# Row-to-column numbering of the sums, two-dimensional load patterns, and merged output stores in a row-sum kernel

A Trainium2 kernel in Tile, reviewed for correctness before it was run.

## The reference

~~~python
import numpy as np
def setup_inputs():
    batch, seq, dim = 32, 512, 1024
    return {
        "x": np.random.randn(batch, seq, dim).astype(np.float32),
    }
def reference(x: np.ndarray) -> np.ndarray:
    return np.sum(x, axis=-1).astype(np.float32)
import numpy as _np_drawn
_drawn = setup_inputs
def setup_inputs():
    _np_drawn.random.seed(184264718)
    return _drawn()
~~~

## The kernel before

This version passed the check below.

~~~python
import copy
from contextlib import ExitStack
import concourse.bass as bass
import concourse.tile as tile
from concourse import bass_utils, mybir
from concourse._compat import with_exitstack
def issue_first_load_at_entry(nc):
    main, *rest = nc.main_func.blocks
    SP = mybir.EngineType.SP
    for block in rest:
        insts = list(block.instructions)
        at = next(
            (k for k, i in enumerate(insts) if isinstance(i, mybir.InstDMACopy) and i.engine == SP),
            None,
        )
        if at is None:
            continue
        load = insts.pop(at)
        assert not load.sync_info.on_wait
        block.instructions = insts
        entry = list(main.instructions)
        k = next(k for k, i in enumerate(entry) if isinstance(i, mybir.InstDrain) and i.engine == SP)
        main.instructions = entry[:k] + [load] + entry[k:]
        return
def order_waits(nc):
    def with_first(inst, names):
        waits = sorted(
            inst.sync_info.on_wait, key=lambda w: not (w.ant_name or "").startswith(names)
        )
        info = mybir.SyncInfo(on_wait=waits, on_update=inst.sync_info.on_update)
        return copy.replace(inst, sync_info=info)
    SP = mybir.EngineType.SP
    for block in nc.main_func.blocks:
        insts = list(block.instructions)
        for k, inst in enumerate(insts):
            if inst.sync_info is None or len(inst.sync_info.on_wait) < 2:
                continue
            if isinstance(inst, (mybir.InstActivation, mybir.InstCustomDveAnt)):
                insts[k] = with_first(inst, "DMA")
            elif isinstance(inst, mybir.InstDMACopy) and inst.engine == SP:
                insts[k] = with_first(inst, "DVE")
        block.instructions = insts
def wait_for_the_store_at_the_clear(nc):
    end = nc.main_func.blocks[-1]
    insts = list(end.instructions)
    stored = [
        i.sync_info.on_update[0].ant_name
        for b in nc.main_func.blocks
        for i in b.instructions
        if isinstance(i, mybir.InstDMACopy) and i.engine == mybir.EngineType.SP
    ][-1]
    at = next(
        k
        for k, i in enumerate(insts)
        if isinstance(i, mybir.InstDrain) and i.engine == mybir.EngineType.SP
    )
    info = insts[at].sync_info
    (wait,) = [w for w in info.on_wait if w.ant_name == stored]
    rest = [w for w in info.on_wait if w.ant_name != stored]
    insts[at] = copy.replace(
        insts[at], sync_info=mybir.SyncInfo(on_wait=rest, on_update=info.on_update)
    )
    clear = next(
        k
        for k, i in enumerate(insts)
        if i.engine == mybir.EngineType.Pool and isinstance(i, mybir.InstISA)
    )
    info = insts[clear].sync_info
    assert info is None or not (info.on_wait or info.on_update)
    insts[clear] = copy.replace(
        insts[clear], sync_info=mybir.SyncInfo(on_wait=[wait], on_update=[])
    )
    at = next(
        k
        for k in range(clear + 1, len(insts))
        if insts[k].engine == mybir.EngineType.Pool and isinstance(insts[k], mybir.InstEventSemaphore)
    )
    assert insts[at].sync_info.on_wait and "gather" in insts[at].sync_info.on_wait[0].ant_name
    met = insts.pop(at)
    insts.insert(clear, met)
    end.instructions = insts
@with_exitstack
def kernel_body(
    ctx: ExitStack,
    tc: tile.TileContext,
    x: bass.AP,
    out: bass.AP,
):
    nc = tc.nc
    nc.at_finalize(issue_first_load_at_entry)
    nc.at_finalize(order_waits)
    nc.at_finalize(wait_for_the_store_at_the_clear)
    fp32 = mybir.dt.float32
    P = 128
    batch, seq, dim = x.shape
    rows = batch * seq
    J = rows // P
    BIG = 16
    LONG = J - BIG
    rows_in = x.flatten_outer_dims()
    rows_out = out.rearrange("b s -> (b s)")
    x_a = rows_in[: P * BIG].rearrange("(p j) d -> p j d", p=P)
    x_b = rows_in[P * BIG :].rearrange("(p j) d -> p j d", p=P)
    out_a = rows_out[: P * BIG].rearrange("(p j) -> p j", p=P)
    out_b = rows_out[P * BIG :].rearrange("(p j) -> p j", p=P)
    def rows_from(j, n):
        return x_b[:, j : j + n, :] if j < LONG else x_a[:, j - LONG : j - LONG + n, :]
    last = 0
    FIRST = 7
    pieces = (560, 464)
    LINE = 64
    with (
        tc.tile_pool(name="small", bufs=1) as smallpool,
        tc.tile_pool(name="in", bufs=3) as inpool,
        tc.tile_pool(name="unread", bufs=4, space=bass.MemoryType.PSUM) as upool,
        tc.tile_pool(name="stage", bufs=1) as stpool,
        tc.manual_schedule(),
    ):
        seed = smallpool.tile([P, LINE // 2], fp32)
        sums = stpool.tile([P, J], fp32)
        def vec(dst, src):
            return nc.vector.tensor_reduce(
                out=dst, in_=src, axis=mybir.AxisListType.X, op=mybir.AluOpType.add
            )
        def hold(inst, until, reason):
            tc.add_manual_dep(
                inst.ins,
                until.ins.name,
                mybir.DependencyInfo(mybir.DependencyClass.Sync, mybir.DependencyReason.DATA),
                reason=reason,
            )
        def halves(dst, src):
            n = src.shape[-1] // 2
            return nc.vector.tensor_tensor_reduce(
                out=src[:, :n],
                in0=src[:, :n],
                in1=src[:, n:],
                scale=1.0,
                scalar=0.0,
                op0=mybir.AluOpType.add,
                op1=mybir.AluOpType.add,
                accum_out=dst,
            )
        def act(dst, src, n):
            unread = upool.tile([P, dim], fp32)
            nc.scalar.activation(
                out=unread[:, :n],
                in_=src,
                func=mybir.ActivationFunctionType.Copy,
                accum_out=dst,
            )
        sums_of = []
        def rows(t, a, n, j, n_act, pairs=False):
            nv = n - n_act
            block = t[:, a * dim : (a + n) * dim].rearrange("p (n d) -> p n d", d=dim)
            load = nc.sync.dma_start(out=block, in_=rows_from(j, n))
            if pairs:
                for q in range(nv):
                    sums_of.append(halves(sums[:, j + q : j + q + 1], block[:, q, :]))
            else:
                sums_of.append(vec(sums[:, j : j + nv], block[:, :nv, :]))
            for q in range(nv, n):
                act(sums[:, j + q : j + q + 1], block[:, q, :], dim)
            return load
        def store(eng, dst, j0, j1):
            return eng.dma_start(out=dst, in_=sums[:, j0:j1])
        nc.vector.memset(seed[:, :1], 0.0)
        unread = upool.tile([P, dim], fp32)
        ready = nc.scalar.activation(
            out=unread[:, :1], in_=seed[:, :1], func=mybir.ActivationFunctionType.Copy
        )
        j = last
        t = inpool.tile([P, BIG * dim + LINE], fp32)
        rows(t, 0, FIRST, j, 0)
        first = sums_of[-1]
        wholes = [LONG, *range(BIG, LONG, BIG)]
        for k, at in enumerate(wholes):
            t = inpool.tile([P, BIG * dim + LINE], fp32)
            if k < len(wholes) - 1:
                load = rows(t, 0, BIG, at, 0)
            else:
                rows(t, 0, BIG, at, 7, pairs=True)
            if k == 0:
                hold(load, ready, "no second load while the first one's descriptors are made")
            if k == 1:
                hold(load, first, "no descriptors of later loads while the first ones start")
        t = inpool.tile([P, BIG * dim + LINE], fp32)
        rows(t, FIRST, 6, j + FIRST, 2, pairs=True)
        two = rows(t, FIRST + 6, 2, j + FIRST + 6, 1, pairs=True)
        a = BIG - 1
        j += a
        c, width = pieces
        whole = t[:, a * dim + c : BIG * dim + 2]
        nc.vector.memset(whole[:, width + 1 :], 0.0)
        part = t[:, a * dim : a * dim + c]
        nc.sync.dma_start(out=part, in_=rows_from(j, 1)[:, 0, :c])
        nc.sync.dma_start(out=whole[:, :width], in_=rows_from(j, 1)[:, 0, c:])
        late = "its packets come behind those of the loads"
        hold(store(nc.scalar, out_b[:, BIG:], BIG, LONG), two, late)
        hold(store(nc.scalar, out_a, LONG, J), two, late)
        halves(whole[:, width : width + 1], part)
        halves(sums[:, j : j + 1], whole)
        store(nc.sync, out_b[:, :BIG], 0, BIG)
_INS = ['x']
_OUTS = [((32, 512), 'float32')]
def kernel(**inputs):
    import numpy as _np
    import concourse.bacc as _bacc
    import concourse.tile as _tile
    from concourse import mybir as _mybir
    from concourse.bass_utils import run_bass_kernel_spmd as _run
    nc = _bacc.Bacc("TRN2", target_bir_lowering=False, num_devices=1)
    arrays, args = {}, []
    for name in _INS:
        a = _np.ascontiguousarray(inputs[name])
        if a.dtype.kind in "iu":
            a = a.astype(_np.int64)
        arrays[f"in_{name}_dram"] = a
        args.append(nc.dram_tensor(f"in_{name}_dram", a.shape, _mybir.dt.from_np(a.dtype), kind="ExternalInput").ap())
    for i, (shape, dtype) in enumerate(_OUTS):
        dt = _mybir.dt.from_np(_np.dtype(dtype))
        args.append(nc.dram_tensor(f"out_{i}_dram", shape, dt, kind="ExternalOutput").ap())
    with _tile.TileContext(nc) as tc:
        kernel_body(tc, *args)
    r = _run(nc, [arrays], core_ids=[0])
    got = tuple(r.results[0][f"out_{i}_dram"] for i in range(len(_OUTS)))
    return got[0]
~~~

## The change

The change gives the sums one order: columns 0 to 15 hold the first 2048 rows, and columns 16 to 127 hold the other 14336. Each block is viewed as one flat run per partition, so every load becomes a two-dimensional copy with a long contiguous row. The far block's results can then leave in a single store from the ScalarE queue, where two were needed before. The near block's results leave last, from the SP queue.

~~~diff
--- before.py
+++ after.py
@@ -95,17 +95,19 @@
     batch, seq, dim = x.shape
     rows = batch * seq
     J = rows // P
     BIG = 16
-    LONG = J - BIG
     rows_in = x.flatten_outer_dims()
     rows_out = out.rearrange("b s -> (b s)")
-    x_a = rows_in[: P * BIG].rearrange("(p j) d -> p j d", p=P)
-    x_b = rows_in[P * BIG :].rearrange("(p j) d -> p j d", p=P)
-    out_a = rows_out[: P * BIG].rearrange("(p j) -> p j", p=P)
-    out_b = rows_out[P * BIG :].rearrange("(p j) -> p j", p=P)
+    near = rows_in[: P * BIG].rearrange("(p j) d -> p (j d)", p=P)
+    far = rows_in[P * BIG :].rearrange("(p j) d -> p (j d)", p=P)
+    out_near = rows_out[: P * BIG].rearrange("(p j) -> p j", p=P)
+    out_far = rows_out[P * BIG :].rearrange("(p j) -> p j", p=P)
+    def cols_from(j, c, n):
+        at = j * dim + c
+        return near[:, at : at + n] if j < BIG else far[:, at - BIG * dim : at - BIG * dim + n]
     def rows_from(j, n):
-        return x_b[:, j : j + n, :] if j < LONG else x_a[:, j - LONG : j - LONG + n, :]
+        return cols_from(j, 0, n * dim)
     last = 0
     FIRST = 7
     pieces = (560, 464)
     LINE = 64
@@ -152,9 +154,9 @@
         sums_of = []
         def rows(t, a, n, j, n_act, pairs=False):
             nv = n - n_act
             block = t[:, a * dim : (a + n) * dim].rearrange("p (n d) -> p n d", d=dim)
-            load = nc.sync.dma_start(out=block, in_=rows_from(j, n))
+            load = nc.sync.dma_start(out=t[:, a * dim : (a + n) * dim], in_=rows_from(j, n))
             if pairs:
                 for q in range(nv):
                     sums_of.append(halves(sums[:, j + q : j + q + 1], block[:, q, :]))
             else:
@@ -172,9 +174,9 @@
         j = last
         t = inpool.tile([P, BIG * dim + LINE], fp32)
         rows(t, 0, FIRST, j, 0)
         first = sums_of[-1]
-        wholes = [LONG, *range(BIG, LONG, BIG)]
+        wholes = range(BIG, J, BIG)
         for k, at in enumerate(wholes):
             t = inpool.tile([P, BIG * dim + LINE], fp32)
             if k < len(wholes) - 1:
                 load = rows(t, 0, BIG, at, 0)
@@ -192,16 +194,15 @@
         c, width = pieces
         whole = t[:, a * dim + c : BIG * dim + 2]
         nc.vector.memset(whole[:, width + 1 :], 0.0)
         part = t[:, a * dim : a * dim + c]
-        nc.sync.dma_start(out=part, in_=rows_from(j, 1)[:, 0, :c])
-        nc.sync.dma_start(out=whole[:, :width], in_=rows_from(j, 1)[:, 0, c:])
+        nc.sync.dma_start(out=part, in_=cols_from(j, 0, c))
+        nc.sync.dma_start(out=whole[:, :width], in_=cols_from(j, c, width))
         late = "its packets come behind those of the loads"
-        hold(store(nc.scalar, out_b[:, BIG:], BIG, LONG), two, late)
-        hold(store(nc.scalar, out_a, LONG, J), two, late)
+        hold(store(nc.scalar, out_far, BIG, J), two, late)
         halves(whole[:, width : width + 1], part)
         halves(sums[:, j : j + 1], whole)
-        store(nc.sync, out_b[:, :BIG], 0, BIG)
+        store(nc.sync, out_near, 0, BIG)
 _INS = ['x']
 _OUTS = [((32, 512), 'float32')]
 def kernel(**inputs):
     import numpy as _np
~~~

## The check

The check is the build for the chip, then a run in the instruction-level simulator with its race detector on. The run must end, and the outputs must be finite and agree with the reference within bounds. The ways it can end:

A. it passes
B. a data race: two accesses to the same memory (SBUF, PSUM or DRAM) that nothing orders, a PSUM bank conflict among them
C. a semaphore race: a wait that different increments can meet, or an increment or clear that is not ordered with a wait and can change what the wait sees
D. deadlock or hang: instructions wait on each other for ever, whether the build finds the cycle, the simulator stops, or the run times out
E. NaN or inf turns up in an output or on the way
F. wrong values: finite, but they differ from the reference by more than the check allows
G. a read of memory that was never written or still holds another tile's data, or an access out of bounds
H. the build refuses the kernel: no space, an operand or instruction that the hardware rules do not allow, or a check of the builder such as low-precision accumulation
I. the chip stops the program with an error

## The review, before the run

**Index map (the main edit).** `rows` is 16384, `J` is 128 and `BIG` is 16. `near` is [128, 16384] and `far` is [128, 114688].
- `cols_from` subtracts `BIG * dim` for `j >= 16`. `wholes = range(BIG, J, BIG)` gives 16, 32, …, 112, which is seven trips, as before.
- The last trip reads `far[:, 98304:114688]`, exactly to the end.
- No load crosses the near/far boundary. Near loads cover rows 0–6, 7–12, 13–14 and 15.
- For row 15, `cols_from(15, 0, 560)` and `cols_from(15, 560, 464)` read 15360–15919 and 15920–16383.
- Column `j` of `sums` is near row `16p + j`, or far row `112p + j - 16`. `out_near` takes 0:16 and `out_far` takes 16:128 with the same `(p j)` split. All 128 columns are stored once.

**Stale names.** `LONG`, `x_a`, `x_b`, `out_a` and `out_b` have no remaining use. `len(wholes)` works on a range.

**Shapes.** `t[:, a * dim : (a + n) * dim]` covers the same bytes as `block`, which the reductions still read. Grouping `(j d)` merges steps 1024 and 1, so it is one legal run.

**Descriptor size.** A whole load has 16384 fp32 per partition, which is exactly 64 KiB. The Trainium skill's DMA page treats rows longer than 64 KiB as the ones to be cut. Even if this one were cut, 16384 divides evenly, so the count stays far below 65,535 per engine. The outer dim is 128 on both sides.

**Far store against its writers.** Columns 16–111 come from `vec`. Columns 112–120 come from `halves`, and 121–127 from seven activations. The former `out_b[:, BIG:]` store also depended on DVE, ACT and `two`, so no new kind of wait appears. The merged store is still traced after all its writers.

**Near store.** Columns 0–6, 7–10, 13 and 15 come from DVE; columns 11, 12 and 14 come from ACT. This is unchanged, and the DRAM regions of the two stores are disjoint.

**Input slots.** Nine tiles rotate over three slots of 65,792 bytes, about 193 KiB per partition, as before. Tile orders each reuse behind the readers of the old tile. The two `hold` calls on loads still fall on trips 0 and 1.

**PSUM.** The `unread` tiles take two banks each across four buffers, which is eight banks, unchanged.

**Uninitialised reads.** `whole` has 466 columns. 464 are loaded, column 464 is written by `accum_out`, and column 465 by the memset. Tile 0 reads only its seven loaded rows. The last tile reads only rows 7–15 and the tail.

**Semaphores.** There are now 14 hardware DMAs, where there were 15. If the eight lanes are taken in turn, the final store moves from lane 6 to lane 5, shared with the sixth load. DVE consumed that load before the store's DVE wait could be met, so the two increments are ordered. The ACT store keeps lane 4, whose earlier load is also consumed by then.

**Finalize passes.** `stored` looks up the last SP copy's semaphore by name, so the lane shift follows automatically. All eight lanes are still used, so `(wait,) = ...` should match once. The SP drain keeps the ACT store's wait; the Pool clear gets the SP store's wait. The first SP load still has no wait, so `assert not load.sync_info.on_wait` holds.

**Numerics.** All sums stay fp32. Only which rows take the `pairs` and ACT paths changes.

The place deserving least trust is the exact 64 KiB row in `load = nc.sync.dma_start(...)`, followed by the finalize passes that rely on lane names.

A 87%, B 2%, C 3%, D 1%, E 0.5%, F 2%, G 1%, H 3%, I 0.5%

Forecast: A

## The result

The version passed the check. It also gave the right result on a Trainium2 chip.

## Which parts matter

Each of these was run through the same check:

- the change without its part at lines 156 to 156 (from `load = nc.sync.dma_start(out=block, in_=rows_from(j, n))`) of the kernel before: passed the check

## Why

The version passes, and it also gave the right result on a chip. Most of what follows is reasoning from the code; the passing runs agree with it but do not isolate each place.

**Index map.** `cols_from` selects `near` for `j < BIG`, otherwise `far` at `at - BIG * dim`. `wholes = range(BIG, J, BIG)` gives 16, 32, 48, 64, 80, 96 and 112, which is seven trips. The last reads `far` columns 98304 to 114688, exactly its width. Without the subtraction that read would be 114688 to 131072, wholly outside `far`, and earlier trips would read rows 16 places too far on (not run).

**Output map.** Column `j` of `sums` now means near row `16p + j` for `j < 16` and far row `112p + j - 16` otherwise. The two stores use the same split: `store(nc.scalar, out_far, BIG, J)` and `store(nc.sync, out_near, 0, BIG)`. The loads and stores had to move together. Had the stores kept the old columns, with the near block at 112 to 127, the outputs would be finite and misplaced (not run).

**The changed order of `wholes`.** The block that takes `pairs=True` and seven activations now starts at column 112 instead of 96. Columns 112 to 120 come from `halves` and 121 to 127 from ScalarE. Every row is still summed once, in fp32.

**The load pattern.** A full load is 16384 fp32 per partition, or 65,536 bytes. With the flat `in_=rows_from(j, n)` kept and the destination left as the three-dimensional `block`, the kernel also passed. The new destination slice is therefore not needed for the check; both forms name the same bytes of `t`. That run keeps the flat 64 KiB source row, so it does not test the old source pattern.

**Merged store.** It reads columns 16 to 127, written by `vec`, `halves` and `act`, and is issued after all those writers in the code. `hold(..., two, late)` only places it behind a load; the data waits come from Tile's tracking of `sums`. The near store writes a disjoint part of the output.

**Slots.** Nine input tiles of 65,792 bytes rotate over three slots, and four two-bank `unread` slots fill PSUM. The change touches neither count.

**Finalize passes.** There are 14 hardware DMAs, down from 15. `wait_for_the_store_at_the_clear` finds the last SP copy's semaphore by name, and `(wait,) = [...]` requires exactly one match on the SP drain. The build ended, so the match held. A last store issued from ScalarE instead would make `stored` name a load's semaphore; if the match still held and the two DMAs did not share a semaphore, the clear would no longer wait for the final store by that route (not run).

**Not settled.** No run shows which semaphore each DMA received, how descriptors were cut, or what the merged store does for time.

## On a chip

The result says this version was also right on a Trainium2 chip, so the simulator pass is backed by hardware for that result. Nothing shown says how many chip runs were made, so rare timing-dependent behaviour stays open, above all around the hand-moved wait in `wait_for_the_store_at_the_clear`.

## The review in hindsight

The forecast was right. The deciding step was the index map: it worked `cols_from` out to the last trip, "`far[:, 98304:114688]`, exactly to the end", and then matched the columns of `sums` against both stores. That answered the wrong-value and out-of-bounds faults that a slip in the renumbering would cause.

The place it trusted least, the 64 KiB row, did no harm. The run with the old destination keeps that row on the source side and passes too.

The semaphore paragraph is conditional: "If the eight lanes are taken in turn". No code shown assigns lanes, so the lane numbers stay unconfirmed, though the run with the race detector ended cleanly. The review marked the condition openly and did not rest the forecast on it alone, so this is a limit rather than an error.

## What to carry to other kernels

When a change renumbers rows or columns, write down what each index means before and after, then check loads, reductions and stores against that one table, including the last trip's end address. When DMAs are merged or removed, reread every pass that looks up an instruction or semaphore by position or name. When load rows get longer, compute the bytes per row and the descriptors per engine; the Trainium skill's page "DMA: Bandwidth & Descriptors" gives the limit of 65,535 per engine for DMAs issued from SP or ACT.
